# A change to a kernel

A Trainium2 kernel in raw Bass for eight cores. Each change is traced through the code before it is run; then its result is given, and at the end why.

## The inputs

From the reference program:

~~~python
D_MODEL = 1024
BATCH = 32
SEQ = 256
DEPTH = 2
DEC_BATCH = 2
DEC_SEQ = 4096
PAST_LEN = 256
GRID_W = 64
N_MIXERS = 2
N_ATTN_LAYERS = (DEPTH + N_MIXERS - 1) // N_MIXERS
N_CONV_LAYERS = DEPTH // N_MIXERS
HEAD_DIM = 64
N_HEADS = D_MODEL // HEAD_DIM
N_KV_HEADS = 4
GROUP = N_HEADS // N_KV_HEADS
WINDOW = 128
BLOCK = 128
ROPE_THETA = 10000.0
CONV_WIDTH = 31
CONV_PAD = (CONV_WIDTH - 1) // 2
D_FF = 4 * D_MODEL
N_MOD = 6
DN_ALPHA = (2.0 * DEPTH) ** 0.25
DN_BETA = (8.0 * DEPTH) ** -0.25
LN_EPS = 1e-5
NEG_INF = -1e30
ATTN_SCALE = HEAD_DIM ** -0.5
def setup_inputs(seed: int = 0) -> dict:
    key = jax.random.key(seed)
    ks = jax.random.split(key, 32)
    f32 = jnp.float32
    D = D_MODEL
    nrm = lambda k, shape, s: jax.random.normal(k, shape, f32) * s
    w_q_k = nrm(ks[0], (N_ATTN_LAYERS, D, (N_HEADS + N_KV_HEADS) * HEAD_DIM), D ** -0.5)
    w_v = nrm(ks[1], (N_ATTN_LAYERS, D, N_KV_HEADS * HEAD_DIM), DN_BETA * D ** -0.5)
    return {
        "x_prompt": nrm(ks[2], (BATCH, SEQ, D), 1.0),
        "x_sample": nrm(ks[3], (DEC_BATCH, DEC_SEQ, D), 1.0),
        "cache_k": nrm(ks[4], (DEC_BATCH, N_ATTN_LAYERS, PAST_LEN, N_KV_HEADS, HEAD_DIM), 1.0),
        "cache_v": nrm(ks[5], (DEC_BATCH, N_ATTN_LAYERS, PAST_LEN, N_KV_HEADS, HEAD_DIM), DN_BETA),
        "c": nrm(ks[6], (DEC_BATCH, D), 1.0),
        "c_ctx": nrm(ks[7], (D,), 1.0),
        "ada_w": nrm(ks[8], (DEPTH, D, N_MOD * D), 0.5 * D ** -0.5),
        "ada_b": nrm(ks[9], (DEPTH, N_MOD * D), 0.02),
        "attn_w_qkv": jnp.concatenate([w_q_k, w_v], axis=-1),
        "attn_w_o": nrm(ks[10], (N_ATTN_LAYERS, D, D), DN_BETA * D ** -0.5),
        "attn_sink": nrm(ks[11], (N_ATTN_LAYERS, N_HEADS), 0.5),
        "conv_pw1_w": nrm(ks[12], (N_CONV_LAYERS, D, 2 * D), D ** -0.5),
        "conv_pw1_b": nrm(ks[13], (N_CONV_LAYERS, 2 * D), 0.02),
        "conv_dw_w": nrm(ks[14], (N_CONV_LAYERS, CONV_WIDTH, D), CONV_WIDTH ** -0.5),
        "conv_dw_b": nrm(ks[15], (N_CONV_LAYERS, D), 0.02),
        "conv_norm_g": 1.0 + nrm(ks[16], (N_CONV_LAYERS, D), 0.02),
        "conv_norm_b": nrm(ks[17], (N_CONV_LAYERS, D), 0.02),
        "conv_pw2_w": nrm(ks[18], (N_CONV_LAYERS, D, D), DN_BETA * D ** -0.5),
        "conv_pw2_b": nrm(ks[19], (N_CONV_LAYERS, D), 0.02),
        "ln1_g": 1.0 + nrm(ks[20], (DEPTH, D), 0.02),
        "ln1_b": nrm(ks[21], (DEPTH, D), 0.02),
        "mlp_w1": nrm(ks[22], (DEPTH, D, D_FF), D ** -0.5),
        "mlp_b1": nrm(ks[23], (DEPTH, D_FF), 0.02),
        "mlp_w2": nrm(ks[24], (DEPTH, D_FF, D), DN_BETA * D_FF ** -0.5),
        "mlp_b2": nrm(ks[25], (DEPTH, D), 0.02),
        "ln2_g": 1.0 + nrm(ks[26], (DEPTH, D), 0.02),
        "ln2_b": nrm(ks[27], (DEPTH, D), 0.02),
    }
~~~

## The kernel

This version passes the check below. Parts that the changes do not touch are left out, as marked.

~~~python
import numpy as np
import concourse.bass as bass
import concourse.mybir as mybir
from concourse.bass_utils import run_bass_kernel_spmd
F32 = mybir.dt.float32
BF16 = mybir.dt.bfloat16
AF = mybir.ActivationFunctionType
ALU = mybir.AluOpType
DTSZ = {F32: 4, BF16: 2}
D = 1024
ALPHA = 4.0 ** 0.25
EPS = 1e-5
SCALE = 0.125
VEC_SPECS = [("ada_b0", 48), ("ada_b1", 48), ("ln1_g0", 8), ("ln1_b0", 8), ("ln2_g0", 8), ("ln2_b0", 8),
             ("ln1_g1", 8), ("ln1_b1", 8), ("ln2_g1", 8), ("ln2_b1", 8), ("b1_0", 32), ("b1_1", 32),
             ("b2_0", 8), ("b2_1", 8), ("pw1_b", 16), ("dw_b", 8), ("cn_g", 8), ("cn_b", 8),
             ("pw2_b", 8), ("es", 8), ("valid", 2)]
VOFF = {}
_o = 0
for _n, _c in VEC_SPECS:
    VOFF[_n] = _o
    _o += _c
NVEC = _o
PIECES = ([f"ada{l}_{j}{h}" for l in range(2) for j in range(6) for h in "ab"] + ["kv", "wqa", "wqb", "woa", "wob"] +
          [f"w{i}_{l}_{f}{h}" for l in range(2) for i in (1, 2) for f in range(4) for h in "ab"] +
          ["pvala", "pvalb", "pgatea", "pgateb", "dg0", "dg1", "pw2a", "pw2b"])
PIDX = {n: i for i, n in enumerate(PIECES)}
class Signal:
    def __init__(self, nc, name, known):
        self.name, self.sem, self.known = name, nc.alloc_semaphore(name), known
        self.count, self.values = 0, {}
    def on(self, event, by=1):
        assert event not in self.values, (self.name, event)
        self.count += by
        self.values[event] = self.count
        return self.sem, by
    def at(self, event):
        return self.known[event] if self.known is not None else 1
class After:
    def __init__(self, engine):
        self.engine, self.passed = engine, {}
    def wait_ge(self, signal, event):
        value = signal.at(event)
        if self.passed.get(signal.name, 0) < value:
            self.passed[signal.name] = value
            self.engine.wait_ge(signal.sem, value)
class Banks:
    def __init__(self, known):
        self.freed, self.known, self.values = [()] * 8, known, {}
    def fill(self, pe_after, bank, group, *freed_by):
        for signal, event in self.freed[bank]:
            pe_after.wait_ge(signal, event)
        assert group not in self.values, group
        self.freed[bank] = freed_by
        self.values[group] = bank
        return bank
    def of(self, group):
        return self.known[group] if self.known is not None else 0
TILES = [[(0, 512), (512, 512)], [(0, 352), (352, 352), (704, 352)]]
OWN0 = [0, 16]
OWN = [[(0, 512), (512, 512)], [(16, 512), (528, 512)]]
NTOK = [1024, 1056]
SEGS = [[(s * 256, 256, s * 286 + 15) for s in range(4)], [(0, 1056, 0)]]
UCOLS = [4 * 286, 1056]
QBLOCKS = [(1, 0, 16, 112)] + [(n + 2, 16 + n * 128, 128, 0) for n in range(8)] + [(10, 1040, 16, 0)]
SWAP16 = [(i + 16) % 32 for i in range(32)]
def tiles(s, stage):
    if (s, stage) == (1, "mlp1"):
        return OWN[1] + [(528, 256), (784, 256)]
    return (OWN if stage in ("pw2", "mlp1") else TILES)[s]
def whole(t):
    return min(t, 1)
def attn_units(s):
    out = []
    if s == 0:
        for jp in range(2):
            for b in range(8):
                out.append((len(out), jp, [("blk", b // 2 * 2), ("blk", b // 2 * 2 + 1)], b * 128, 128, [None, None], 0))
    else:
        for jp in range(2):
            for (e, qcol, nqw, mq0) in QBLOCKS:
                masks = [2 if e == 2 else 0, 3 if e == 9 else 1, None, None, None]
                out.append((len(out), jp, [("blk", e - 1), ("blk", e + 1), ("blk", e), ("ctx", 0), ("ctx", 1)], qcol, nqw, masks, mq0))
    return out
UNITS = [attn_units(0), attn_units(1)]
KEYS = [[(u[0], i) for u in UNITS[s] for i in range(len(u[2]))] for s in range(2)]
PT_SLOTS = 4
TAP_PARTS = [range(6 * i, 6 * i + 6 if i < 4 else 31) for i in range(5)]
def glu_parts(s, a0, tw):
    out, x0 = [], a0
    while x0 < a0 + tw:
        for (c0, ln, u0) in SEGS[s]:
            if c0 <= x0 < c0 + ln:
                e = min(a0 + tw, c0 + ln)
                out.append((x0, e - x0, u0 + x0 - c0))
                x0 = e
                break
    return out
def hids(s, l, f, t, h):
    return [("hid", s, l, f, t, m) for m in range(4 * h, 4 * h + 4)]
def lins(s, stage, f, t, h):
    return [("lin", s, stage, f, t, m) for m in range(4 * h, 4 * h + 4)]
def linear(s, stage):
    return [x for t in range(len(tiles(s, stage))) for h in range(2) for x in lins(s, stage, 0, t, h)]
def mlp(s, l):
    nt = len((TILES, OWN)[l][s])
    blocks = []
    for f in range(4):
        by_tile = [(t, h) for t in range(nt) for h in range(2)]
        by_half = [(t, h) for h in range(2) for t in range(nt)]
        o = [x for t, h in (by_tile if f == 0 else by_half) for x in hids(s, l, f, t, h)]
        if (s, l, f) == (1, 1, 3):
            by_tile = [(t, h) for t in (0, 2, 3) for h in range(2)]
        o += [x for t, h in (by_tile if f == 3 else by_half) for x in lins(s, f"mlp{l}", f, t, h)]
        blocks.append(o)
    return blocks
def glu(s):
    return [("glu", s, t, m) for h in range(2) for t in range(len(TILES[s])) for m in range(4 * h, 4 * h + 4)]
def attn(s, first, per):
    plan, n = [], len(KEYS[s])
    for k in range(n + 2):
        at = first + k * per
        if k < n:
            plan.append((at, ("sc", s, k)))
        if 0 <= k - 2 < n:
            plan.append((at, ("pv", s, k - 2)))
            u, i = KEYS[s][k - 2]
            if i == len(UNITS[s][u][2]) - 1:
                plan.append((at, ("den", s, u)))
                plan.append((at + 0.95 * per, ("ao", s, u)))
    return plan
def norm(key, first, r1, r2, lag=2):
    plan = [(first + c * r1, ("sq", key, c)) for c in range(8)]
    plan += [(first + c * r1 + lag, ("st", key, c)) for c in range(8)]
    end = first + 7 * r1 + lag
    plan += [(end + 1, ("var", key)), (end + 2, ("rstd", key))]
    plan += [(end + 3 + p * 2 * r2, ("nrm", key, p)) for p in range(4)]
    plan += [(end + 3 + p * 2 * r2 + 2.2, ("use", key, p)) for p in range(4)]
    if key[1] in ("wo", "mlp0", "pw2"):
        plan += [(end + 3 + p * 2 * r2 + 3.6, ("res", key, p)) for p in range(4)]
    return plan
def merge(main, *plans):
    todo = sorted((x for p in plans for x in p), key=lambda x: x[0])
    out, i = [], 0
    for n, step in enumerate(main):
        while i < len(todo) and todo[i][0] <= n:
            out.append(todo[i][1])
            i += 1
        out.append(step)
    return out + [x for _, x in todo[i:]]
def after(main, step):
    return main.index(step) + 1
def conv_part(s, work, lead, gap, span, start):
    main, plan, at = [], [], 0
    def other(n):
        nonlocal at
        main.extend(work[at:at + n])
        at += n
    other(lead)
    for o in range(2):
        main.append(("sec", "T"))
        for g in range(2):
            for part in range(5):
                main.append(("tap", s, o, g, part))
                other(gap)
        main.append(("sec", "D"))
        plan += norm((s, "cn", o), start + len(main) + 1, 1, 1.2 if s == 0 else 1)
        other(span)
    return main, plan, work[at:]
def schedule():
    o = [("sec", "A")]
    o += [("ada", 0, j, h) for j in range(2) for h in range(2)] + [("coef0", 0), ("coef0", 1)]
    for t in range(2):
        o += [("prep0", 0, t)] + [("k", 0, t, m) for m in range(2)] + [("v", 0, b) for b in range(4 * t, 4 * t + 4)]
    for h in range(2):
        o += [("q", 0, t, m) for t in range(2) for m in range(4 * h, 4 * h + 4)] + [("prep0", 1, h)]
    o += [("prep0", 1, 2), ("preph",)]
    main = [("rk", "halo", m) for m in range(2)] + [("v", 1, b) for b in (0, 1, 10, 11)]
    main += [("rk", t, m) for t in range(3) for m in range(2)] + [("rq", t, m) for h in range(2) for t in range(3) for m in range(4 * h, 4 * h + 4)]
    adas = [(2 + 4 * i, ("ada", 0, 2 + i // 2, i % 2)) for i in range(8)]
    o += [("sec", "B")] + merge(main, attn(0, 1, 1.05), adas)
    o += [("gate0", 0), ("gate0", 1), ("coef", 1, 0), ("coef", 1, 1)]
    b0 = mlp(0, 0)
    main = linear(0, "wo") + [("v", 1, b) for b in range(2, 10)] + b0[0][:8] + [("idle",)] * 8 + b0[0][8:] + b0[1] + b0[2]
    plans = [norm((0, "wo", 0), 2, 1, 1), norm((0, "wo", 1), 16.5, 1, 1, 3.5)]
    plans += [attn(1, 24, 0.87), [(42, ("sec", "C2"))]]
    plans += [[(70 + 4 * i, ("ada", 1, i // 2, i % 2)) for i in range(6)] + [(95, ("coef", 2, 0)), (95, ("coef", 2, 1))]]
    o += [("sec", "C")] + merge(main, *plans)
    c0, b1 = mlp(1, 0), mlp(0, 1)
    main = linear(1, "wo") + b0[3] + c0[0]
    plans = [norm((1, "wo", t), after(main, ("lin", 1, "wo", 0, t, 0)) + 1, 1, 1) for t in range(3)]
    x = after(main, ("lin", 0, "mlp0", 3, 0, 0)) + 1
    plans += [norm((0, "mlp0", 0), x, 1, 1.3), norm((0, "mlp0", 1), x + 11, 1, 1.3)]
    x = after(main, ("hid", 1, 0, 0, 0, 0))
    plans += [[(x + 4 * i, ("ada", 1, 3 + i // 2, i % 2)) for i in range(6)] + [(x + 30, ("coef", 3, 0)), (x + 30, ("coef", 3, 1))]]
    main += glu(0)
    part, plan, rest = conv_part(0, c0[1] + c0[2] + c0[3], 12, 1, 23, len(main))
# ... lines 198 to 205 left out
    part, plan, rest = conv_part(1, b1[1] + b1[2] + b1[3], 8, 1, 16, len(main))
# ... lines 207 to 228 left out
        _, s, stage, f, t, m = step
        name = f"w2_{stage[3]}_{f}" if stage[:3] == "mlp" else stage
        return [f"{name}{'ab'[m // 4]}.{s}"]
    if kind == "glu":
        return [f"pgate{'ab'[step[3] // 4]}.{step[1]}", f"pval{'ab'[step[3] // 4]}.{step[1]}"]
    if kind == "tap":
        return [f"dg{step[3]}.{step[1]}"]
    return []
SLOTS = 5
def place_pieces(steps):
    order, last = [], {}
    for n, step in enumerate(steps):
        for p in pieces_of(step):
            if p not in last:
                order.append(p)
            last[p] = n
    free, slot, before, loads = [(-1, i, None) for i in range(SLOTS)], {}, {}, {}
    for p in order:
        free.sort(key=lambda x: x[:2])
        n, i, prev = free.pop(0)
        slot[p], before[p] = i, prev
        loads.setdefault(n, []).append(("load", p))
        free.append((last[p], i, p))
    out = list(loads.get(-1, []))
    for n, step in enumerate(steps):
        out.append(step)
        out += loads.get(n, [])
    return out, slot, before, {p: steps[n] for p, n in last.items()}
STEPS, SLOT, BEFORE, LAST_USE = place_pieces(schedule())
def build_program(known=None):
    nc = bass.Bass("TRN2", target_bir_lowering=False)
    dI = lambda n, s: nc.dram_tensor(n, s, F32, kind="ExternalInput").ap()
    dO = lambda n, s: nc.dram_tensor(n, s, F32, kind="ExternalOutput").ap()
    W = dI("W", [len(PIECES), 128, 8, 512])
# ... lines 263 to 274 left out
    kPo = dO("kP", [128, 2, 1024])
    vPo = dO("vP", [128, 8, 256])
    def sb(name, shape, dtype):
        return nc.alloc_sbuf_tensor(name, [128] + shape, dtype).ap()
    VEC = sb("VEC", [NVEC], F32)
    MODS = sb("MODS", [2, 48, 2], F32)
    COEF = sb("COEF", [4, 2, 5, 8], F32)
    CTMP = sb("CTMP", [8], F32)
    EPSC = sb("EPSC", [2], F32)
    CIN = sb("CIN", [8, 2], F32)
    SILUC = sb("SILUC", [8, 32], BF16)
    MEANW = sb("MEANW", [128], BF16)
    ONES = sb("ONES", [64], BF16)
    RING = [sb(f"RING{i}", [8, 512], BF16) for i in range(SLOTS)]
    RP = sb("RP", [2, 8, 512], F32)
    H = [sb("HP", [8, 1024], BF16), sb("HS", [8, 1056], BF16)]
    RS_BYTES, X_BYTES = 8 * 1056 * 4, 64 * 1024
    ARENA = sb("ARENA", [(RS_BYTES + X_BYTES) // 4], F32)
    ps = nc.alloc_psum_tensor("ps", [128, 8, 512], F32).ap()
    def view(at, shape, dtype):
        cnt = int(np.prod(shape))
        assert at % 4 == 0 and at + cnt * DTSZ[dtype] <= RS_BYTES + X_BYTES, at
        ap = ARENA[:, at // 4:(at + cnt * DTSZ[dtype] + 3) // 4]
        if dtype != F32:
            ap = ap.bitcast(dtype)[:, 0:cnt]
        if len(shape) > 1:
            names = " ".join(f"d{i}" for i in range(len(shape)))
            ap = ap.rearrange(f"p ({names}) -> p {names}", **{f"d{i}": n for i, n in enumerate(shape)})
        return ap
    RS = view(0, [8, 1056], F32)
    XT = view(0, [3, 8, 352], F32)
    X0 = RS_BYTES
    Q = [view(X0 + 32768, [8, 1024], BF16), view(0, [8, 1056], BF16)]
    KT = [view(X0 + 24576, [2, 1024], BF16), view(16896, [2, 1536], BF16)]
    VA = [view(X0 + 28672, [8, 4, 64], BF16), view(23040, [12, 4, 64], BF16)]
    KC, VC = view(29184, [2, 256], BF16), view(30208, [2, 4, 64], BF16)
    XH = view(X0, [8, 512], F32)
    PT = view(X0, [PT_SLOTS, 1024], BF16)
    DEN = view(X0 + 8192, [2, 512], F32)
    RT = [[view(X0 + 12288 + i * 2048, [512], F32) for i in range(2)], [view(31232, [352], F32), view(X0 + 61440, [352], F32)]]
    HT = [view(X0 + 12288 + i * 2048, [512], F32) for i in range(3)]
    UP = [view(X0, [8, UCOLS[s]], BF16) for s in range(2)]
    HH = view(X0 + 16384, [8, 512], BF16)
    KOUT, VOUT = view(X0 + 49152, [2, 1024], F32), view(X0 + 57344, [8, 256], F32)
    ROPE = view(X0 + 49152, [2, 1536], F32)
    ACC = view(X0 + 49152, [8, 512], F32)
    ADAT = view(X0 + 63488, [4, 32], F32)
    ZB = [view(X0 + 18432 + i * 1024, [512], BF16) for i in range(4)]
    ZQ = [view(X0 + 22528 + i * 1024, [512], BF16) for i in range(4)]
    SG = [view(X0 + 18432 + i * 2048, [512], F32) for i in range(2)]
    RSTD = [view(X0 + 26624 + i * 2048, [512], F32) for i in range(2)]
    MASKS = view(X0 + 47616, [4, 128], BF16)
    HID = [view(X0 + 30720, [8, NTOK[s]], BF16) for s in range(2)]
    def vcol(name, i=0):
        o = VOFF[name] + i
        return VEC[:, o:o + 1]
    def vrange(name, n):
        return VEC[:, VOFF[name]:VOFF[name] + n]
    def cf(sub, cond, k, c):
        return COEF[:, sub, cond, k, c:c + 1]
    def res(s, c, a0, tw):
        return RP[:, a0 // 512, c, 0:tw] if s == 0 else RS[:, c, a0:a0 + tw]
    def z_of(key, c):
        s, stage, t = key
        if stage == "cn":
            return ACC[:, c, :]
        a0, tw = tiles(s, stage)[t]
        return res(s, c, a0, tw)
    def width(key):
        return 512 if key[1] == "cn" else tiles(key[0], key[1])[key[2]][1]
    NEXT = {"wo": ("mlp0", 1), "mlp0": ("pw1", 2), "pw2": ("mlp1", 3)}
    KEY_ORDER = [x[1] for x in STEPS if x[0] == "sq" and x[2] == 0]
    KEY_NO = {key: n for n, key in enumerate(KEY_ORDER)}
    CHUNKS = [(x[1], x[2]) for x in STEPS if x[0] == "sq"]
    CHUNK_NO = {x: n for n, x in enumerate(CHUNKS)}
    SC_ORDER = [(x[1], x[2]) for x in STEPS if x[0] == "sc"]
    SC_NO = {x: n for n, x in enumerate(SC_ORDER)}
    DEN_ORDER = [(x[1], x[2]) for x in STEPS if x[0] == "den"]
    HT_ORDER = [x for x in STEPS if x[0] == "hid" and x[1:3] == (0, 0)]
    HT_NO = {x: n for n, x in enumerate(HT_ORDER)}
    GLUS = [x for x in STEPS if x[0] == "glu"]
    GLU_NO = {x: n for n, x in enumerate(GLUS)}
    ADAS = [x for x in STEPS if x[0] == "ada"]
    ROPES = [x for x in STEPS if x[0] in ("rk", "rq")]
    ROPE_BUF = {x: 0 if x[1] == "halo" else n % 2 for n, x in enumerate(ROPES)}
    ROPE_PREV = {x: next((y for y in reversed(ROPES[:n]) if ROPE_BUF[y] == ROPE_BUF[x]), None) for n, x in enumerate(ROPES)}
    made = {}
    def signal(name):
        made[name] = Signal(nc, name, known[0][name] if known else None)
        return made[name]
    vec_in, cond_in, mask_in, rope_in = signal("vec_in"), signal("cond_in"), signal("mask_in"), signal("rope_in")
    w_in = [signal(f"w_in{i}") for i in range(SLOTS)]
    xp_in, xs_in = [signal(f"xp_in{t}") for t in range(2)], [signal(f"xs_in{t}") for t in range(3)]
    xr_in, xh_in, kc_in, vc_in = signal("xr_in"), signal("xh_in"), signal("kc_in"), signal("vc_in")
    k_out, v_out = signal("k_out"), signal("v_out")
# ... lines 370 to 372 left out
    prep_h, prep_r = signal("prep_h"), signal("prep_r")
    ada_turned = signal("ada_turned")
    k_mm, v_mm, q_mm, rope_mm = signal("k_mm"), signal("v_mm"), signal("q_mm"), signal("rope_mm")
    k_set, v_set, q_set = signal("k_set"), signal("v_set"), signal("q_set")
    k_copy, v_copy = signal("k_copy"), signal("v_copy")
    rope_a, rope_b, rope_sin, rope_set = signal("rope_a"), signal("rope_b"), signal("rope_sin"), signal("rope_set")
    sc_mm, exp_set, masked, pv_mm = signal("sc_mm"), signal("exp_set"), signal("masked"), signal("pv_mm")
    den_set, den_ln, rec_set, ao_set = signal("den_set"), signal("den_ln"), signal("rec_set"), signal("ao_set")
# ... lines 381 to 387 left out
    DONE = {"ada": ada_mm, "k": k_mm, "v": v_mm, "q": q_mm, "rk": rope_mm, "rq": rope_mm, "lin": lin_mm, "hid": hid_mm,
            "glu": val_mm, "tap": tap_mm}
    def square_by_dve(step):
        _, s, l, f, t, m = step
        return s == 0 and l == 0
    def hid_ready(step):
        return (hid_d if square_by_dve(step) else hid_a), step
    def pe_program(pe):
# ... lines 396 to 404 left out
        def bank(kind):
            n[kind] += 1
            return section[kind][n[kind] % len(section[kind])]
        def weights(p):
            q.wait_ge(w_in[SLOT[p]], p)
            return RING[SLOT[p]]
        for step in STEPS:
# ... lines 412 to 424 left out
            elif kind == "k" and step[3] == 0:
# ... lines 426 to 432 left out
                for kc in range(8):
                    q.wait_ge(prep_h, (0, "qkv", t, kc))
                    for m, x in enumerate(keys):
                        i = pe.matmul(ps[:, kb[m], 0:tw], slot[:, kc, m * 128:(m + 1) * 128], H[0][:, kc, a0:a0 + tw], start=kc == 0, stop=kc == 7)
# ... lines 437 to 443 left out
            elif kind == "v" and step[1] == 1:
# ... lines 445 to 447 left out
                if blk in (0, 1, 10, 11):
                    q.wait_ge(prep_h, ("halo", 7))
                    src, c0 = HH, (0, 128, 256, 384)[(0, 1, 10, 11).index(blk)]
                else:
                    q.wait_ge(prep_h, (1, "qkv", 2, 7))
                    src, c0 = H[1], 16 + (blk - 2) * 128
                for kc in range(8):
                    i = pe.matmul(ps[:, b, 0:256], src[:, kc, c0:c0 + 128], slot[:, kc, 256:512], start=kc == 0, stop=kc == 7)
                i.then_inc(*v_mm.on(step))
            elif kind == "q":
# ... lines 458 to 461 left out
                for kc in range(8):
                    q.wait_ge(prep_h, (0, "qkv", t, kc))
                    i = pe.matmul(ps[:, b, 0:tw], slot[:, kc, m % 4 * 128:(m % 4 + 1) * 128], H[0][:, kc, a0:a0 + tw], start=kc == 0, stop=kc == 7)
                i.then_inc(*q_mm.on(step))
            elif kind in ("rk", "rq"):
# ... lines 467 to 470 left out
                for kc in range(8):
                    q.wait_ge(prep_h, ("halo", kc) if t == "halo" else (1, "qkv", t, kc))
                    i = pe.matmul(ps[:, b, 0:tw], slot[:, kc, m % 4 * 128:(m % 4 + 1) * 128], src[:, kc, a0:a0 + tw], start=kc == 0, stop=kc == 7)
                i.then_inc(*rope_mm.on(step))
            elif kind == "sc":
                _, s, k = step
                u, i = KEYS[s][k]
                _, jp, keys, qcol, nqw, masks, mq0 = UNITS[s][u]
                blk, e = keys[i]
                if s == 0:
                    q.wait_ge(k_set, ("k", 0, 1, 1))
                    q.wait_ge(q_set, ("q", 0, 1, 7))
                else:
                    q.wait_ge(rope_set, ("rq", 2, 7))
                    q.wait_ge(kc_in, "kc")
                for b in range(2):
                    banks.fill(q, b, step + (b,), (exp_set, step))
                for half in range(2):
                    rows = slice(64 * half, 64 * half + 64)
                    k_ap = KC[rows, jp, e * 128:(e + 1) * 128] if blk == "ctx" else KT[s][rows, jp, e * 128:(e + 1) * 128]
                    mm = pe.matmul(ps[:, half, 0:4 * nqw], k_ap, Q[s][rows, 4 * jp:4 * jp + 4, qcol:qcol + nqw], start=True, stop=True)
                mm.then_inc(*sc_mm.on(step))
            elif kind == "pv":
# ... lines 494 to 507 left out
                if masks[i] is None:
                    q.wait_ge(exp_set, ("sc", s, k))
                else:
                    q.wait_ge(masked, ("sc", s, k))
                p_ap = PT[:, SC_NO[(s, k)] % PT_SLOTS, 0:8 * nqw].rearrange("p (j n) -> p j n", j=2)
                for half in range(2):
# ... lines 514 to 518 left out
            elif kind == "lin":
# ... lines 520 to 525 left out
                for kc in range(8):
                    if stage == "wo":
                        q.wait_ge(ao_set, (s, len(UNITS[s]) - 1))
                    elif stage == "pw2":
                        q.wait_ge(swish_set, (s, t, kc))
# ... lines 531 to 534 left out
            elif kind == "hid":
# ... lines 536 to 539 left out
                for kc in range(8):
                    q.wait_ge(prep_h, (s, f"mlp{l}", t, kc))
                    i = pe.matmul(ps[:, b, 0:tw], slot[:, kc, m % 4 * 128:(m % 4 + 1) * 128], H[s][:, kc, a0:a0 + tw], start=kc == 0, stop=kc == 7)
                i.then_inc(*hid_mm.on(step))
            elif kind == "st":
# ... lines 545 to 552 left out
                q.wait_ge(ln_sq, key + (c,))
                pe.matmul(ps[:, st_banks[1], 0:tw], MEANW, ZQ[no][:, 0:tw], start=c == 0, stop=c == 7).then_inc(*ln_mm.on(key + (c,)))
            elif kind == "glu":
                _, s, t, m = step
                a0, tw = TILES[s][t]
                for what, p in zip(("gate", "val"), pieces_of(step)):
                    slot = weights(p)
                    b = banks.fill(q, bank("lin"), (what,) + step, (gate_set, step) if what == "gate" else (up_set, step))
                    for kc in range(8):
                        q.wait_ge(prep_h, (s, "pw1", t, kc))
                        i = pe.matmul(ps[:, b, 0:tw], slot[:, kc, m % 4 * 128:(m % 4 + 1) * 128], H[s][:, kc, a0:a0 + tw], start=kc == 0, stop=kc == 7)
                    i.then_inc(*(gate_mm if what == "gate" else val_mm).on(step))
            elif kind == "tap":
                _, s, o, g, part = step
                slot = weights(f"dg{g}.{s}").rearrange("p c n -> p (c n)")
                q.wait_ge(up_set, ("glu", s, len(TILES[s]) - 1, 7))
                if s == 1:
                    q.wait_ge(up_set, "edges")
# ... lines 571 to 583 left out
    def act_program(act):
        q = After(act)
        q.wait_ge(cond_in, "c")
        act.activation(SILUC.rearrange("p c (a k) -> p c a k", k=2), CIN.unsqueeze(2).to_broadcast([128, 8, 16, 2]), AF.Silu).then_inc(*silu_set.on("silu"))
        q.wait_ge(vec_in, "vec")
        act.activation(vrange("es", 8), vrange("es", 8), AF.Exp).then_inc(*es_set.on("es"))
        q.wait_ge(const_set, "meanw")
        for step in STEPS:
            kind = step[0]
            if kind == "prep0":
# ... lines 594 to 597 left out
                for c in range(8):
                    act.activation(H[s][:, c, a0:a0 + tw], RP[:, t, c, :] if s == 0 else XT[:, t, c, :], AF.Identity, bias=cf(0, s, 1, c), scale=cf(0, s, 0, c)).then_inc(*prep_h.on((s, "qkv", t, c)))
            elif kind == "preph":
                q.wait_ge(xh_in, "x")
                for c in range(8):
                    act.activation(HH[:, c, :], XH[:, c, :], AF.Identity, bias=cf(0, 1, 1, c), scale=cf(0, 1, 0, c)).then_inc(*prep_h.on(("halo", c)))
            elif kind == "k":
                _, s, t, m = step
                a0, tw = TILES[0][t]
                q.wait_ge(k_mm, step)
                act.activation(KT[0][:, m, a0:a0 + tw], ps[:, banks.of(step), 0:tw], AF.Copy).then_inc(*k_set.on(step))
            elif kind == "v":
                _, s, blk = step
                q.wait_ge(v_mm, step)
                act.activation(VA[s][:, blk, :, :], ps[:, banks.of(step), 0:256].rearrange("p (j d) -> p j d", j=4), AF.Copy).then_inc(*v_set.on(step))
            elif kind == "sc":
                _, s, k = step
                nqw = UNITS[s][KEYS[s][k][0]][4]
                no = SC_NO[(s, k)]
                q.wait_ge(sc_mm, step)
                if no >= PT_SLOTS:
                    q.wait_ge(pv_mm, ("pv",) + SC_ORDER[no - PT_SLOTS])
                act.activation(PT[:, no % PT_SLOTS, 0:8 * nqw].rearrange("p (j n) -> p j n", j=2), ps[:, 0:2, 0:4 * nqw], AF.Exp, scale=SCALE).then_inc(*exp_set.on(step))
            elif kind == "den":
                _, s, u = step
                den = DEN[:, u % 2, 0:4 * UNITS[s][u][4]]
                q.wait_ge(den_set, (s, u))
                act.activation(den, den, AF.Ln).then_inc(*den_ln.on((s, u)))
                q.wait_ge(den_ln, (s, u))
                act.activation(den, den, AF.Exp, scale=-1.0).then_inc(*rec_set.on((s, u)))
            elif kind == "hid":
                _, s, l, f, t, m = step
                a0, tw = tiles(s, f"mlp{l}")[t]
                c0 = a0 - OWN0[s] if l == 1 else a0
                b = banks.of(step)
                q.wait_ge(hid_mm, step)
                if square_by_dve(step):
                    no = HT_NO[step]
                    if no >= 3:
                        q.wait_ge(hid_d, HT_ORDER[no - 3])
                    else:
                        q.wait_ge(rope_set, ROPES[-1])
                    act.activation(HT[no % 3][:, 0:tw], ps[:, b, 0:tw], AF.Relu, bias=vcol(f"b1_{l}", f * 8 + m)).then_inc(*relu_set.on(step))
                else:
                    act.activation(ps[:, b, 0:tw], ps[:, b, 0:tw], AF.Relu, bias=vcol(f"b1_{l}", f * 8 + m)).then_inc(*relu_set.on(step))
                    q.wait_ge(relu_set, step)
                    act.activation(HID[s][:, m, c0:c0 + tw], ps[:, b, 0:tw], AF.Square).then_inc(*hid_a.on(step))
            elif kind == "sq":
                _, key, c = step
                tw, no = width(key), CHUNK_NO[(key, c)]
                q.wait_ge(*z_written(key, c))
                if no >= 4:
                    q.wait_ge(ln_mm, CHUNKS[no - 4][0] + (CHUNKS[no - 4][1],))
                act.activation(ZQ[no % 4][:, 0:tw], z_of(key, c), AF.Square).then_inc(*ln_sq.on(key + (c,)))
            elif kind == "var":
                key = step[1]
# ... lines 654 to 656 left out
                if no >= 2:
                    q.wait_ge(ln_out, KEY_ORDER[no - 2] + (7,))
                act.activation(rstd, ps[:, banks.of(("ln1", key)), 0:width(key)], AF.Square).then_inc(*ln_msq.on(key))
            elif kind == "rstd":
                key = step[1]
                rstd = RSTD[KEY_NO[key] % 2][:, 0:width(key)]
                q.wait_ge(ln_var, key)
                act.activation(rstd, rstd, AF.Ln, bias=EPSC[:, 1:2] if key[1] == "wo" else EPSC[:, 0:1]).then_inc(*ln_lg.on(key))
                q.wait_ge(ln_lg, key)
                act.activation(rstd, rstd, AF.Exp, scale=-0.5).then_inc(*ln_rstd.on(key))
            elif kind == "use":
                _, key, p = step
                s, stage, t = key
                for c in (2 * p, 2 * p + 1):
                    z = z_of(key, c)
                    q.wait_ge(ln_out, key + (c,))
                    if stage == "cn":
                        h0 = OWN0[s] + t * 512
                        act.activation(H[s][:, c, h0:h0 + 512], z, AF.Silu, bias=vcol("cn_b", c), scale=vcol("cn_g", c)).then_inc(*swish_set.on((s, t, c)))
                    elif stage == "mlp1":
                        act.activation(z, z, AF.Identity, bias=vcol("ln2_b1", c), scale=vcol("ln2_g1", c)).then_inc(*fin_set.on(key + (c,)))
                    else:
                        stage2, sub = NEXT[stage]
                        a0, tw = tiles(s, stage)[t]
                        q.wait_ge(coef_set, ("coef", sub, s))
                        act.activation(H[s][:, c, a0:a0 + tw], z, AF.Identity, bias=cf(sub, s, 1, c), scale=cf(sub, s, 0, c)).then_inc(*prep_h.on((s, stage2, t, c)))
            elif kind == "glu":
                _, s, t, m = step
# ... lines 685 to 687 left out
                no = GLU_NO[step]
                q.wait_ge(ln_mm, (s, "mlp0", len(TILES[s]) - 1, 7))
                if no >= 2:
                    q.wait_ge(up_set, GLUS[no - 2])
                act.activation(SG[no % 2][:, 0:tw], ps[:, b, 0:tw], AF.Sigmoid, bias=vcol("pw1_b", 8 + m)).then_inc(*gate_set.on(step))
    def z_written(key, c):
        s, stage, t = key
        if stage == "cn":
            return conv_set, (s, t, c)
        return acc_set, ("lin", s, stage, 3 if stage[:3] == "mlp" else 0, t, c)
    def dve_program(dve):
# ... lines 699 to 705 left out
        for step in STEPS:
# ... lines 707 to 727 left out
            elif kind == "coef":
# ... lines 729 to 731 left out
                C = lambda k: COEF[:, sub, cond, k, :]
                mod = lambda j: MODS[:, l, (j0 + j) * 8:(j0 + j + 1) * 8, cond]
                q.wait_ge(mods_set, ("ada", l, j0 + 2, 1))
                if coef_last:
                    q.wait_ge(coef_set, coef_last[-1])
                coef_last.append(step)
                dve.tensor_scalar(CTMP, mod(1), 1.0, None, ALU.add).then_inc(*coef_set.on(step + (0,)))
                dve.tensor_scalar(C(2), vrange(g, 8), ALPHA, None, ALU.mult).then_inc(*coef_set.on(step + (1,)))
                dve.tensor_tensor(C(3), mod(2), vrange(bias, 8), ALU.mult).then_inc(*coef_set.on(step + (2,)))
                dve.tensor_copy(C(4), mod(2)).then_inc(*coef_set.on(step + (3,)))
# ... lines 742 to 748 left out
            elif kind == "k":
                _, s, t, m = step
                a0, tw = TILES[0][t]
                q.wait_ge(k_set, step)
                dve.tensor_copy(KOUT[:, m, a0:a0 + tw], ps[:, banks.of(step), 0:tw]).then_inc(*k_copy.on(step))
            elif kind == "v" and step[1] == 0:
                q.wait_ge(v_set, step)
                dve.tensor_copy(VOUT[:, step[2], :], ps[:, banks.of(step), 0:256]).then_inc(*v_copy.on(step))
            elif kind == "q":
                _, s, t, m = step
# ... lines 759 to 761 left out
            elif kind in ("rk", "rq"):
                _, t, m = step
                b, rt = banks.of(step), RT[ROPE_BUF[step]]
                q.wait_ge(rope_mm, step)
                q.wait_ge(rope_in, "rope")
                q.wait_ge(prep_h, ("halo", 7))
                if ROPE_PREV[step] is not None:
                    q.wait_ge(rope_set, ROPE_PREV[step])
                if t == "halo":
                    cos = ROPE[:, 0, :].rearrange("p (a n) -> p a n", n=256)[:, 0:6:5, :]
# ... lines 772 to 778 left out
            elif kind == "sc":
# ... lines 780 to 782 left out
                if masks[i] is not None:
                    p_ap = PT[:, SC_NO[(s, k)] % PT_SLOTS, 0:8 * nqw].rearrange("p (g q) -> p g q", g=8)
                    q.wait_ge(mask_in, "masks")
                    q.wait_ge(exp_set, step)
                    dve.tensor_tensor(p_ap, p_ap, MASKS[:, masks[i], mq0:mq0 + nqw].unsqueeze(1).to_broadcast([128, 8, nqw]), ALU.mult).then_inc(*masked.on(step))
            elif kind == "den":
                _, s, u = step
                _, jp, keys, qcol, nqw, masks, mq0 = UNITS[s][u]
                o = VOFF["es"] + 4 * jp
                q.wait_ge(pv_mm, ("pv", s, KEYS[s].index((u, len(keys) - 1))))
                q.wait_ge(es_set, "es")
                no = DEN_ORDER.index((s, u))
                if no > 1:
                    q.wait_ge(ao_set, DEN_ORDER[no - 2])
                dve.tensor_tensor(DEN[:, u % 2, 0:4 * nqw].rearrange("p (g q) -> p g q", g=4), ps[:, banks.of(("pd", s, u)), 0:4 * nqw].rearrange("p (g q) -> p g q", g=4),
                                  VEC[:, o:o + 4].unsqueeze(2).to_broadcast([128, 4, nqw]), ALU.add).then_inc(*den_set.on((s, u)))
            elif kind == "ao":
                _, s, u = step
                _, jp, keys, qcol, nqw, masks, mq0 = UNITS[s][u]
                q.wait_ge(rec_set, (s, u))
                dve.tensor_tensor(H[s][:, 4 * jp:4 * jp + 4, qcol:qcol + nqw], ps[:, banks.of(("po", s, u)), 0:4 * nqw].rearrange("p (g q) -> p g q", g=4),
                                  DEN[:, u % 2, 0:4 * nqw].rearrange("p (g q) -> p g q", g=4), ALU.mult).then_inc(*ao_set.on((s, u)))
            elif kind == "hid" and square_by_dve(step):
                _, s, l, f, t, m = step
                a0, tw = TILES[0][t]
                b = banks.of(step)
                q.wait_ge(relu_set, step)
                dve.scalar_tensor_tensor(HID[0][:, m, a0:a0 + tw], ps[:, b, 0:tw], vcol(f"b1_{l}", f * 8 + m), HT[HT_NO[step] % 3][:, 0:tw],
                                         ALU.add, ALU.mult).then_inc(*hid_d.on(step))
            elif kind == "lin":
# ... lines 813 to 823 left out
                elif stage == "pw2":
                    q.wait_ge(prep_r, (s, "pw1", len(TILES[s]) - 1, 7))
                else:
                    q.wait_ge(prep_r, (s, stage, t, m))
# ... lines 828 to 846 left out
            elif kind == "glu":
                _, s, t, m = step
                a0, tw = TILES[s][t]
                if t == 0 and m == 0:
                    if s == 0:
                        q.wait_ge(pv_mm, ("pv", 1, len(KEYS[1]) - 1))
                        q.wait_ge(rope_set, ROPES[-1])
                        q.wait_ge(ao_set, (1, len(UNITS[1]) - 1))
                        q.wait_ge(hid_d, HT_ORDER[-1])
                    else:
# ... lines 857 to 870 left out
                if s == 1 and t == 2 and m == 7:
                    q.wait_ge(up_set, step)
                    dve.tensor_scalar(UP[1][:, :, 0:16], UP[1][:, :, 0:16], vcol("valid", 0), None, ALU.mult).then_inc(*up_set.on("edge0"))
                    dve.tensor_scalar(UP[1][:, :, 1040:1056], UP[1][:, :, 1040:1056], vcol("valid", 1), None, ALU.mult).then_inc(*up_set.on("edges"))
            elif kind == "tap" and step[4] == 4:
                _, s, o, g, part = step
                q.wait_ge(tap_mm, step)
                if o == 0:
                    q.wait_ge(rope_set, ROPES[-1])
                else:
                    q.wait_ge(swish_set, (s, 0, 7))
                for i in range(4):
                    c = g * 4 + i
                    dve.tensor_scalar(ACC[:, c, :], ps[:, banks.of(("tap", s, o, g, i)), 0:512], vcol("dw_b", c), None, ALU.add).then_inc(*conv_set.on((s, o, c)))
    def pool_program(pool):
        q = After(pool)
        for step in STEPS:
# ... lines 888 to 896 left out
            elif step == ("sec", "C"):
                q.wait_ge(pv_mm, ("pv", 0, len(KEYS[0]) - 1))
                pool.dma_start(out=MASKS, in_=masks_d).then_inc(*mask_in.on("masks", 16))
            elif kind == "preph":
                q.wait_ge(prep_h, (1, "qkv", 2, 7))
                pool.dma_start(out=KC, in_=kctx_d).then_inc(*kc_in.on("kc", 16))
                pool.dma_start(out=VC, in_=vctx_d).then_inc(*vc_in.on("vc", 16))
            elif kind in ("rk", "rq"):
# ... lines 905 to 910 left out
                else:
                    a0, tw = TILES[1][t]
                    sin, t1, t2 = ROPE[:, 1, 240 + a0:240 + a0 + tw], rt[0][:, 0:tw], rt[1][:, 0:tw]
                    dst = KT[1][:, m, 240 + a0:240 + a0 + tw] if kind == "rk" else Q[1][:, m, a0:a0 + tw]
                q.wait_ge(prep_h, (1, "qkv", 2, 7))
                q.wait_ge(rope_b, step)
                pool.tensor_tensor(t2, t2, sin, ALU.mult).then_inc(*rope_sin.on(step))
                q.wait_ge(rope_sin, step)
                pool.tensor_tensor(dst, t1, t2, ALU.add).then_inc(*rope_set.on(step))
            elif kind == "sq":
                _, key, c = step
                tw, no = width(key), CHUNK_NO[(key, c)]
                q.wait_ge(*z_written(key, c))
                if no >= 4:
                    q.wait_ge(ln_mm, CHUNKS[no - 4][0] + (CHUNKS[no - 4][1],))
                pool.tensor_copy(ZB[no % 4][:, 0:tw], z_of(key, c)).then_inc(*ln_cp.on(key + (c,)))
            elif kind == "res":
                _, key, p = step
                s, stage, t = key
                stage2, sub = NEXT[stage]
                for c in (2 * p, 2 * p + 1):
                    z = z_of(key, c)
                    q.wait_ge(prep_h, (s, stage2, t, c))
                    pool.tensor_scalar(z, z, cf(sub, s, 2, c), cf(sub, s, 3, c), ALU.mult, ALU.add).then_inc(*prep_r.on((s, stage2, t, c)))
    def sp_program(sp):
        q = After(sp)
        sp.dma_start(out=VEC, in_=vecs_d).then_inc(*vec_in.on("vec", 16))
        sp.dma_start(out=CIN, in_=cT).then_inc(*cond_in.on("c", 16))
        sp.dma_start(out=RP[:, 0, :, :], in_=xP[:, 0, :, :]).then_inc(*xp_in[0].on("x", 16))
        q.wait_ge(w_in[SLOT["wqa"]], "wqa")
        for t in range(3):
            sp.dma_start(out=XT[:, t, :, :], in_=xT[:, t, :, :]).then_inc(*xs_in[t].on("x", 16))
        sp.dma_start(out=XH, in_=xH).then_inc(*xh_in.on("x", 16))
        q.wait_ge(k_copy, ("k", 0, 1, 1))
        sp.dma_start(out=kPo, in_=KOUT).then_inc(*k_out.on("k", 16))
        q.wait_ge(v_copy, ("v", 0, 7))
        sp.dma_start(out=vPo, in_=VOUT).then_inc(*v_out.on("v", 16))
        q.wait_ge(k_out, "k")
        q.wait_ge(v_out, "v")
        sp.dma_start(out=ROPE, in_=rope_d).then_inc(*rope_in.on("rope", 16))
        q.wait_ge(pv_mm, ("pv", 1, len(KEYS[1]) - 1))
        sp.dma_start(out=RS, in_=xS).then_inc(*xr_in.on("x", 16))
        for s, t in ((0, 0), (0, 1), (1, 0), (1, 2), (1, 3)):
            a0, tw = tiles(s, "mlp1")[t]
            d0 = a0 - OWN0[s]
            for c in range(0, 8, 2):
                q.wait_ge(fin_set, (s, "mlp1", t, c + 1))
                sp.dma_start(out=(yP, yS)[s][:, c:c + 2, d0:d0 + tw], in_=res(s, slice(c, c + 2), a0, tw)).then_inc(*y_out[s].on((t, c), 16))
        q.wait_ge(y_out[0], (1, 6))
        q.wait_ge(y_out[1], (3, 6))
# ... lines 961 to 967 left out
def _fm(v):
    v = np.asarray(v, np.float32).reshape(-1, 128)
    return np.ascontiguousarray(v.T)
def _wput(out, name, w):
    for i, h in enumerate("ab"):
        out[PIDX[name + h]] = w[:, i * 512:(i + 1) * 512].reshape(8, 128, 512).transpose(1, 0, 2)
def gather_core(r):
    k = r["kP"].reshape(2, 64, 2, 1024).transpose(3, 2, 0, 1).reshape(4, 256, 4, 64)
    return k, r["vP"].transpose(1, 0, 2).reshape(4, 256, 4, 64)
_NC_CACHE = {}
# ... lines 978 to 982 left out
    ada_w, ada_b, wqkv, wo = f(ada_w), f(ada_b), f(attn_w_qkv)[0], f(attn_w_o)[0]
# ... lines 984 to 1007 left out
    def put(name, arr):
        arr = np.asarray(arr, np.float32)
        vec[:, VOFF[name]:VOFF[name] + arr.shape[1]] = arr
# ... lines 1011 to 1028 left out
    for core in range(8):
        b, s0 = core // 4, (core % 4) * 1024
        xp = x_prompt[4 * core:4 * core + 4].reshape(1024, 8, 128).transpose(2, 1, 0)
        def tok(lo, hi):
            out = np.zeros((hi - lo, 1024), np.float32)
            a, e = max(lo, 0), min(hi, 4096)
            out[a - lo:e - lo] = x_sample[b, a:e]
            return out
# ... lines 1037 to 1068 left out
    for core in range(8):
# ... lines 1070 to 1076 left out
~~~

## The check

Each version is built for the chip and then run in the instruction-level simulator with its race detector on. The run must end, and the outputs must be finite and agree with the reference within bounds. A version can fail by a data race, a semaphore race, a deadlock, NaN or inf, wrong values, a read of memory that it has not written, or a refusal by the build. The simulator fills memory that was never written with NaN and refuses most reads of bytes that still belong to an earlier tile.

## Change 1, to the kernel above

~~~diff
--- before.py
+++ after.py
@@ -117,17 +117,15 @@
 def glu(s):
     return [("glu", s, t, m) for h in range(2) for t in range(len(TILES[s])) for m in range(4 * h, 4 * h + 4)]
 def attn(s, first, per):
-    plan, n = [], len(KEYS[s])
-    for k in range(n + 2):
-        at = first + k * per
-        if k < n:
-            plan.append((at, ("sc", s, k)))
-        if 0 <= k - 2 < n:
-            plan.append((at, ("pv", s, k - 2)))
-            u, i = KEYS[s][k - 2]
-            if i == len(UNITS[s][u][2]) - 1:
-                plan.append((at, ("den", s, u)))
-                plan.append((at + 0.95 * per, ("ao", s, u)))
+    plan = []
+    for k, (u, i) in enumerate(KEYS[s]):
+        behind = max(3.5 - 0.5 * i, 2) if s == 1 else 2
+        at = first + (k + behind) * per
+        plan.append((first + k * per, ("sc", s, k)))
+        plan.append((at, ("pv", s, k)))
+        if i == len(UNITS[s][u][2]) - 1:
+            plan.append((at, ("den", s, u)))
+            plan.append((at + 0.95 * per, ("ao", s, u)))
     return plan
 def norm(key, first, r1, r2, lag=2):
     plan = [(first + c * r1, ("sq", key, c)) for c in range(8)]
@@ -159,10 +157,12 @@
     other(lead)
     for o in range(2):
         main.append(("sec", "T"))
+        other(2)
         for g in range(2):
-            for part in range(5):
+            for part in range(len(TAP_PARTS)):
                 main.append(("tap", s, o, g, part))
                 other(gap)
+            other(2)
         main.append(("sec", "D"))
         plan += norm((s, "cn", o), start + len(main) + 1, 1, 1.2 if s == 0 else 1)
         other(span)
@@ -175,15 +175,19 @@
     for h in range(2):
         o += [("q", 0, t, m) for t in range(2) for m in range(4 * h, 4 * h + 4)] + [("prep0", 1, h)]
     o += [("prep0", 1, 2), ("preph",)]
-    main = [("rk", "halo", m) for m in range(2)] + [("v", 1, b) for b in (0, 1, 10, 11)]
-    main += [("rk", t, m) for t in range(3) for m in range(2)] + [("rq", t, m) for h in range(2) for t in range(3) for m in range(4 * h, 4 * h + 4)]
-    adas = [(2 + 4 * i, ("ada", 0, 2 + i // 2, i % 2)) for i in range(8)]
-    o += [("sec", "B")] + merge(main, attn(0, 1, 1.05), adas)
+    main = [("rk", t, m) for t in range(3) for m in range(2)]
+    main += [("rk", "halo", m) for m in range(2)] + [("v", 1, b) for b in (0, 1, 10, 11)]
+    main += [("rq", t, m) for t in range(3) for m in range(4)]
+    adas = [(4 + 2.5 * i, ("ada", 0, 2 + i // 2, i % 2)) for i in range(8)]
+    o += [("sec", "B")] + merge(main, attn(0, 1, 0.7), adas)
     o += [("gate0", 0), ("gate0", 1), ("coef", 1, 0), ("coef", 1, 1)]
     b0 = mlp(0, 0)
-    main = linear(0, "wo") + [("v", 1, b) for b in range(2, 10)] + b0[0][:8] + [("idle",)] * 8 + b0[0][8:] + b0[1] + b0[2]
+    main = linear(0, "wo")
+    late = [("rq", t, m) for t in range(3) for m in range(4, 8)]
+    main += [x for i in range(4) for x in (("v", 1, 2 + 2 * i), ("v", 1, 3 + 2 * i), late[i])]
+    main += [x for i in range(8) for x in (b0[0][i], late[4 + i])] + b0[0][8:] + b0[1] + b0[2]
     plans = [norm((0, "wo", 0), 2, 1, 1), norm((0, "wo", 1), 16.5, 1, 1, 3.5)]
-    plans += [attn(1, 24, 0.87), [(42, ("sec", "C2"))]]
+    plans += [attn(1, 28, 0.87), [(42, ("sec", "C2"))]]
     plans += [[(70 + 4 * i, ("ada", 1, i // 2, i % 2)) for i in range(6)] + [(95, ("coef", 2, 0)), (95, ("coef", 2, 1))]]
     o += [("sec", "C")] + merge(main, *plans)
     c0, b1 = mlp(1, 0), mlp(0, 1)
@@ -235,6 +239,7 @@
         return [f"dg{step[3]}.{step[1]}"]
     return []
 SLOTS = 5
+HOLD = {"ada0_2a": ("preph",), "ada0_2b": ("preph",)}
 def place_pieces(steps):
     order, last = [], {}
     for n, step in enumerate(steps):
@@ -246,6 +251,8 @@
     for p in order:
         free.sort(key=lambda x: x[:2])
         n, i, prev = free.pop(0)
+        if p in HOLD:
+            n = max(n, steps.index(HOLD[p]))
         slot[p], before[p] = i, prev
         loads.setdefault(n, []).append(("load", p))
         free.append((last[p], i, p))
@@ -311,7 +318,8 @@
     XH = view(X0, [8, 512], F32)
     PT = view(X0, [PT_SLOTS, 1024], BF16)
     DEN = view(X0 + 8192, [2, 512], F32)
-    RT = [[view(X0 + 12288 + i * 2048, [512], F32) for i in range(2)], [view(31232, [352], F32), view(X0 + 61440, [352], F32)]]
+    RT = [[view(X0 + 12288 + i * 2048, [512], F32) for i in range(2)], [view(31232, [352], F32), view(X0 + 61440, [352], F32)],
+          [view(X0 + 64000, [352], F32), view(X0 + 54336, [352], F32)]]
     HT = [view(X0 + 12288 + i * 2048, [512], F32) for i in range(3)]
     UP = [view(X0, [8, UCOLS[s]], BF16) for s in range(2)]
     HH = view(X0 + 16384, [8, 512], BF16)
@@ -356,8 +364,9 @@
     GLU_NO = {x: n for n, x in enumerate(GLUS)}
     ADAS = [x for x in STEPS if x[0] == "ada"]
     ROPES = [x for x in STEPS if x[0] in ("rk", "rq")]
-    ROPE_BUF = {x: 0 if x[1] == "halo" else n % 2 for n, x in enumerate(ROPES)}
-    ROPE_PREV = {x: next((y for y in reversed(ROPES[:n]) if ROPE_BUF[y] == ROPE_BUF[x]), None) for n, x in enumerate(ROPES)}
+    ROPE_BUF = {x: 0 if x[1] == "halo" else n % 2 + (2 if x[0] == "rq" and x[2] >= 4 else 0) for n, x in enumerate(ROPES)}
+    ROPE_BUF = {x: {3: 1}.get(i, i) for x, i in ROPE_BUF.items()}
+    ROPE_PREV = {x: next((y for y in reversed(ROPES[:n]) if ROPE_BUF[y] == ROPE_BUF[x]), ("rk", "halo", 1) if ROPE_BUF[x] == 2 else None) for n, x in enumerate(ROPES)}
     made = {}
     def signal(name):
         made[name] = Signal(nc, name, known[0][name] if known else None)
@@ -481,7 +490,7 @@
                     q.wait_ge(k_set, ("k", 0, 1, 1))
                     q.wait_ge(q_set, ("q", 0, 1, 7))
                 else:
-                    q.wait_ge(rope_set, ("rq", 2, 7))
+                    q.wait_ge(rope_set, ("rq", 2, 4 * jp + 3))
                     q.wait_ge(kc_in, "kc")
                 for b in range(2):
                     banks.fill(q, b, step + (b,), (exp_set, step))
@@ -610,11 +619,18 @@
                 _, s, blk = step
                 q.wait_ge(v_mm, step)
                 act.activation(VA[s][:, blk, :, :], ps[:, banks.of(step), 0:256].rearrange("p (j d) -> p j d", j=4), AF.Copy).then_inc(*v_set.on(step))
+                if step == ("v", 0, 7):
+                    q.wait_ge(k_copy, ("k", 0, 1, 1))
+                    act.dma_start(out=kPo, in_=KOUT).then_inc(*k_out.on("k", 16))
+                    q.wait_ge(v_copy, ("v", 0, 7))
+                    act.dma_start(out=vPo, in_=VOUT).then_inc(*v_out.on("v", 16))
             elif kind == "sc":
                 _, s, k = step
                 nqw = UNITS[s][KEYS[s][k][0]][4]
                 no = SC_NO[(s, k)]
                 q.wait_ge(sc_mm, step)
+                if no == 0:
+                    q.wait_ge(prep_h, ("halo", 7))
                 if no >= PT_SLOTS:
                     q.wait_ge(pv_mm, ("pv",) + SC_ORDER[no - PT_SLOTS])
                 act.activation(PT[:, no % PT_SLOTS, 0:8 * nqw].rearrange("p (j n) -> p j n", j=2), ps[:, 0:2, 0:4 * nqw], AF.Exp, scale=SCALE).then_inc(*exp_set.on(step))
@@ -636,7 +652,7 @@
                     if no >= 3:
                         q.wait_ge(hid_d, HT_ORDER[no - 3])
                     else:
-                        q.wait_ge(rope_set, ROPES[-1])
+                        q.wait_ge(rope_set, ("rq", 2, 3))
                     act.activation(HT[no % 3][:, 0:tw], ps[:, b, 0:tw], AF.Relu, bias=vcol(f"b1_{l}", f * 8 + m)).then_inc(*relu_set.on(step))
                 else:
                     act.activation(ps[:, b, 0:tw], ps[:, b, 0:tw], AF.Relu, bias=vcol(f"b1_{l}", f * 8 + m)).then_inc(*relu_set.on(step))
@@ -800,6 +816,8 @@
                 _, s, u = step
                 _, jp, keys, qcol, nqw, masks, mq0 = UNITS[s][u]
                 q.wait_ge(rec_set, (s, u))
+                if s == 1:
+                    q.wait_ge(rope_mm, ("rq", min((qcol + nqw - 1) // 352, 2), 7))
                 dve.tensor_tensor(H[s][:, 4 * jp:4 * jp + 4, qcol:qcol + nqw], ps[:, banks.of(("po", s, u)), 0:4 * nqw].rearrange("p (g q) -> p g q", g=4),
                                   DEN[:, u % 2, 0:4 * nqw].rearrange("p (g q) -> p g q", g=4), ALU.mult).then_inc(*ao_set.on((s, u)))
             elif kind == "hid" and square_by_dve(step):
@@ -941,10 +959,6 @@
         for t in range(3):
             sp.dma_start(out=XT[:, t, :, :], in_=xT[:, t, :, :]).then_inc(*xs_in[t].on("x", 16))
         sp.dma_start(out=XH, in_=xH).then_inc(*xh_in.on("x", 16))
-        q.wait_ge(k_copy, ("k", 0, 1, 1))
-        sp.dma_start(out=kPo, in_=KOUT).then_inc(*k_out.on("k", 16))
-        q.wait_ge(v_copy, ("v", 0, 7))
-        sp.dma_start(out=vPo, in_=VOUT).then_inc(*v_out.on("v", 16))
         q.wait_ge(k_out, "k")
         q.wait_ge(v_out, "v")
         sp.dma_start(out=ROPE, in_=rope_d).then_inc(*rope_in.on("rope", 16))
~~~

### Trace

1. Diff inventory.
 - `attn`: pv lag per key is 2 for s=0 and 3.5, 3, 2.5, 2, 2 for s=1. It touches PT slots, DEN and the po/pd banks.
 - `conv_part`: extra `other(2)` calls. They touch work order and RING slots.
 - `schedule`: halo rk moves after the rk tiles; rq m 4..7 moves into section C; idles go; attn(1) starts at 28.
 - `HOLD`: two RING loads are delayed.
 - `RT[2]`: new scratch at X0+64000 and X0+54336.
 - `ROPE_BUF`, `ROPE_PREV`: reassigned.
 - Waits: sc on rope_set, PT on halo, HT on `("rq", 2, 3)`, ao on rope_mm.
 - The kPo and vPo DMAs move from SP to ACT.

2. attn(1) times, in units of `per` after `first`: pv k=0 at 3.5, 1 at 4, 2 at 4.5, 3 at 5, 4 at 6; k=5 at 8.5. The order stays monotone. Can exp deadlock on `pv_mm` of `SC_ORDER[no - PT_SLOTS]`? sc 4 sits at 4 and pv 0 at 3.5; sc 9 at 9 and pv 5 at 8.5; the last unit has the same pattern. Every slot's pv is an earlier step. den and ao of unit 0 land at 6 and 6.95, before unit 1's first pv at 8.5. s=0 keeps lag 2. The pv bank lines are left out, but unit order is unchanged.

3. `RT[2]` bytes, relative to X0. Buffer 0 is 64000..65408; ADAT is 63488..64000, so they only touch at the boundary, and the arena ends at 65536. Buffer 1 is 54336..55744, inside ROPE (49152..61440). It covers cos columns 1296..1535 and sin columns 0..111. Tile steps read 240..1295; only halo reads the covered columns. Does halo finish first? ROPES is now n=0..5 rk tiles, 6 and 7 halo, 8..19 rq m<4, 20..31 late. Late n=20 gets buffer 2, n=21 gets 3, mapped to 1. The first buffer-2 user has predecessor `("rk", "halo", 1)`, so DVE waits rope_set at 8, after both halo reads by DVE and Pool. Later buffer-2 users wait two back. n=21 waits n=19.

4. VOUT (57344..65536) and KOUT (49152..57344) also lie under the new scratch. DVE waits rope_in; SP issues ROPE after k_out and v_out. The Trainium skill's DMA page says the full increment of 16 means the data landed; these signals have one DMA each. The moved DMAs are legal on ACT. At `("v", 0, 7)` ACT waits v_copy, which DVE makes after `v_set` of the same step, already issued by ACT. No cycle.

5. Halo order: halo writes KT[1] columns 0..255 and 1280..1535, tiles write 240..1295, so 240..255 and 1280..1295 are written twice, now in the other order. Both are projections of the same tokens by position (halo blocks 1 and 10 against the 16-token margins), so values agree; host gathering is left out. Are the writes ordered? Halo m=0 waits rope_set 5, halo m=1 waits 7, and rope_set counts cumulatively, so tile m=0 (n=0, 4) and m=1 (n=1, 5) precede their overlapping halo write.

6. PT (X0..8192) and DEN overlay XH (X0..16384). The first sc may now run before any halo rk, so the old indirect cover through PE is weaker. `if no == 0: q.wait_ge(prep_h, ("halo", 7))` supplies it on ACT, and DEN follows exp through pv. RT[0] is protected by DVE's own halo wait, which on the single prep_h signal also covers all XT reads.

7. Section C main: linear 0..15; v, v, late in 16..27; hid, late in 28..43. `late` is (0,4..7) at 18, 21, 24, 27; t=1 at 29, 31, 33, 35; t=2 at 37, 39, 41, 43. ao overwrites H[1], which late rq still reads. Does the wait name the right tile? Unit 0: columns 0..15, tile 0. Unit 3 (qcol 272, 128): (399)//352 = 1. Last: 1055//352 = 2. rope_mm is monotone, and the skill's tensor page says matmuls complete in program order, so lower tiles and all v reads (last at 26) are covered. ao unit 0 comes near 34, after step 27; unit 3 near 47, after 35. No wait points forward.

8. sc jp=0 reads Q[1] chunks 0..3 and waits `("rq", 2, 3)`, count 20, which covers all K. jp=1 reads chunks 4..7 and waits `("rq", 2, 7)`, count 32. jp=1 starts at k=50, near 71, after 43. RS overwrites RT[1][0], Q and KT only after the final pv, which follows rope_set 32.

9. HT is X0+12288..18432, over RT[0] and the start of HH. After `("rq", 2, 3)` only buffers 1 and 2 are live (31232, X0+61440, X0+64000, X0+54336), none in HT. HH readers (halo rk, v 0, 1, 10, 11) precede rq on PE. The relaxed wait is sufficient. ACC and UP still wait `ROPES[-1]`, which is `("rq", 2, 7)`.

10. Do removed idles starve hid? prep for tile 0 of wo ends near 22, hid starts at 28; tile 1 `use` ends near 38, its hids start at 44. The ln reads of PSUM finish near 36, before C2 at 42. Which banks rq takes in section C depends on left-out lines.

11. RING: section B holds kv, wqa, wqb, leaving two slots for single-use ada pieces. Section C start holds kv, wqb, woa, wob, leaving one; w1 halves arrive after wo's last use at 15. No sixth live piece. HOLD moves loads to preph, before their first use in B; Pool waits there on ACT, which needs neither.

12. conv_part consumes 12+2·(2+14+23) = 90 of 144 for s=0 and 8+2·(2+14+16) = 72 of 96 for s=1. f=3 lins start at 120 and 80, still in the rest. Each norm's lead over o=1's taps is at least unchanged, so `swish_set` (s,0,7) stays earlier. dg0 and dg1 hold two slots across both o, as the loop already implied, leaving three for the work.

13. The riskiest new access is RT[2][1] written inside the live ROPE table; the `("rk", "halo", 1)` predecessor closes it, and the column split keeps 240..1295 intact. The ao write over H[1] is closed by DVE's rope_mm waits. No fault was found in the printed lines; the residue is rq's bank choice in section C. A pass is expected.

Verdict before the run: it passes the check (chance of passing: 81 in 100).

### Result

The version passed the check. It also gave the right result on a Trainium2 chip.

## Why change 1 passed

A near version failed with a data race:

~~~text
RaceCondition: Single-core race (core 0)
WRITE(HS) without proper synchronization with prior op READ(HS) which is PE instruction #1311, but this WRITE is only synchronized with PE instructions through #1306.
Prior Instruction I-1642 :  PE Matmult out=[dt.float32@ps_set+2048:[[4096, 128], [1, 352]]] in=[dt.bfloat16@HS_set:[[8448, 128], [1, 352]], dt.bfloat16@RING1_set+384:[[4096, 128], [1, 128]]] start_tensor_calc=True stop_tensor_calc=False tile_size=(128, 128) tile_position=(0, 0) 
[cut]
~~~

From that version to this one:

~~~diff
--- before.py
+++ after.py
@@ -183,9 +183,10 @@
     o += [("gate0", 0), ("gate0", 1), ("coef", 1, 0), ("coef", 1, 1)]
     b0 = mlp(0, 0)
-    main = linear(0, "wo") + [("v", 1, b) for b in range(2, 10)]
+    main = linear(0, "wo")
     late = [("rq", t, m) for t in range(3) for m in range(4, 8)]
-    main += [x for i in range(8) for x in (b0[0][i], late[i])] + late[8:] + b0[0][8:] + b0[1] + b0[2]
+    main += [x for i in range(4) for x in (("v", 1, 2 + 2 * i), ("v", 1, 3 + 2 * i), late[i])]
+    main += [x for i in range(8) for x in (b0[0][i], late[4 + i])] + b0[0][8:] + b0[1] + b0[2]
     plans = [norm((0, "wo", 0), 2, 1, 1), norm((0, "wo", 1), 16.5, 1, 1, 3.5)]
-    plans += [attn(1, 24, 0.87), [(42, ("sec", "C2"))]]
+    plans += [attn(1, 28, 0.87), [(42, ("sec", "C2"))]]
     plans += [[(70 + 4 * i, ("ada", 1, i // 2, i % 2)) for i in range(6)] + [(95, ("coef", 2, 0)), (95, ("coef", 2, 1))]]
     o += [("sec", "C")] + merge(main, *plans)
@@ -816,4 +817,6 @@
                 _, jp, keys, qcol, nqw, masks, mq0 = UNITS[s][u]
                 q.wait_ge(rec_set, (s, u))
+                if s == 1:
+                    q.wait_ge(rope_mm, ("rq", min((qcol + nqw - 1) // 352, 2), 7))
                 dve.tensor_tensor(H[s][:, 4 * jp:4 * jp + 4, qcol:qcol + nqw], ps[:, banks.of(("po", s, u)), 0:4 * nqw].rearrange("p (g q) -> p g q", g=4),
                                   DEN[:, u % 2, 0:4 * nqw].rearrange("p (g q) -> p g q", g=4), ALU.mult).then_inc(*ao_set.on((s, u)))
~~~

The weak spot is H[1]. The change moves `("rq", t, m)` for m 4 to 7 into section C, where PE still reads H[1] while `ao` on DVE overwrites it with attention output. Before, `q.wait_ge(rope_set, ("rq", 2, 7))` ahead of every s=1 score closed this indirectly. It is now `("rq", 2, 4 * jp + 3)`, which covers only m 0 to 3 for jp=0.

The near version shows the gap. Its message names a WRITE(HS) not ordered after a PE read of HS, 352 wide, weights at `RING1_set+384`, `start_tensor_calc=True`. That is likely `("rq", 0, 7)` at kc=0, because m % 4 = 3 and m=3 is already covered. There `late[3]` stood at main index 31, while unit 0's `ao` was planned at 24 + 6.95 × 0.87 = 30.05, so it was placed before it. The writing unit is not printed; unit 0 (columns 0 to 15) is likely.

Two edits bear on these accesses. `q.wait_ge(rope_mm, ("rq", min((qcol + nqw - 1) // 352, 2), 7))` names the last late rq of each `ao`'s tile; here DVE has already waited for it at that rq's own step, so `After` emits no further wait. The new order puts `late[3]` at 27 and unit 0's `ao` at 34.05, so that wait looks backward. Unit 0's last `pv`, planned at 28 + 6 × 0.87 = 33.22, also follows `late[3]` on PE, and `ao` depends on it through `den`; matmuls complete in program order, so the new order by itself already covers unit 0. The printed code orders the accesses; the message shows the fault where both edits are missing. Neither edit is run without the other.

The trace in hindsight. Step 7 decided it: it ran the late rq indices, the `ao` time and the tile formula.

Step 11 is false in "w1 halves arrive after wo's last use at 15": `woa` is last used at index 11, only `wob` at 15, so not every slot opens after 15. Nothing turned on it.

Step 13 ranks the ROPE scratch first; the near run shows the H[1] write was the place that broke.

Step 10 left rq's banks in section C to unprinted lines, and step 5 left the host's halo gathering unread. The pass settles both for this version, as it does the RING placement.

To carry over. When reads of a buffer are moved later in a schedule and the wait that covered them is relaxed, find the next writer of that buffer. Check that its waits cover the moved reads' completion, by their own increment or a later matmul's, and that those reads stand before it in the step order.
